# A change to a kernel

A Trainium2 kernel in raw Bass. Each change is traced through the code before it is run; then its result is given, and at the end why.

## The inputs

From the reference program:

~~~python
D_MODEL = 1024
BATCH = 1
SEQ = 128
DEPTH = 2
DEC_BATCH = 1
DEC_SEQ = 256
PAST_LEN = 128
GRID_W = 64
CHUNK = 128
Q_BLOCK = 128
SGU_GROUPS = 4
SGU_WIDTH = 256
MLA_HEADS = 4
MLA_Q_LORA = 256
MLA_KV_LORA = 128
MLA_NOPE = 64
MLA_ROPE = 32
MLA_V = 64
NA_HEADS = 4
NA_HEAD_DIM = 64
NA_WIN_ROWS = 8
NA_WIN_COLS = 16
DIFF_HEADS = 4
DIFF_QK_DIM = 64
DIFF_V_DIM = 2 * DIFF_QK_DIM
N_BRANCHES = 4
PEER_HEADS = 8
PEER_N_KEYS = 128
PEER_N_EXPERTS = PEER_N_KEYS * PEER_N_KEYS
PEER_KEY_DIM = 256
PEER_TOPK = 16
PEER_TOKEN_BLOCK = 128
ROPE_THETA = 10000.0
LN_EPS = 1e-6
NEG_BIG = -1e30
DEEPNORM_ALPHA = (2 * DEPTH) ** 0.25
DEEPNORM_BETA = (8 * DEPTH) ** -0.25
SPLITS = (SGU_WIDTH, SGU_WIDTH,
          MLA_Q_LORA, MLA_KV_LORA, MLA_ROPE,
          NA_HEADS * NA_HEAD_DIM, NA_HEADS * NA_HEAD_DIM, NA_HEADS * NA_HEAD_DIM,
          DIFF_HEADS * 2 * DIFF_QK_DIM, DIFF_HEADS * 2 * DIFF_QK_DIM, DIFF_HEADS * DIFF_V_DIM)
IN_WIDTH = sum(SPLITS)
~~~

The reference program's inputs, by name, type and shape:

~~~text
x_prompt: float32 [1, 128, 1024]
x_sample: float32 [1, 256, 1024]
cache_mla_ckv: float32 [1, 2, 128, 128]
cache_mla_krope: float32 [1, 2, 128, 32]
cache_na_k: float32 [1, 2, 128, 4, 64]
cache_na_v: float32 [1, 2, 128, 4, 64]
cache_diff_k: float32 [1, 2, 128, 4, 128]
cache_diff_v: float32 [1, 2, 128, 4, 128]
c: float32 [1, 1024]
c_ctx: float32 [1024]
w_mod: float32 [2, 1024, 6144]
b_mod: float32 [2, 6144]
w_in: float32 [2, 1024, 3232]
sgu_norm_g: float32 [2, 256]
sgu_w: float32 [2, 4, 128, 128]
sgu_b: float32 [2, 4, 128]
mla_q_norm_g: float32 [2, 256]
mla_w_uq: float32 [2, 256, 384]
mla_kv_norm_g: float32 [2, 128]
mla_w_ukv: float32 [2, 128, 512]
na_rpb: float32 [2, 4, 15, 31]
diff_lambda_q1: float32 [2, 64]
diff_lambda_k1: float32 [2, 64]
diff_lambda_q2: float32 [2, 64]
diff_lambda_k2: float32 [2, 64]
diff_norm_g: float32 [2, 128]
w_branch_a: float32 [2, 256, 1024]
w_branch_b: float32 [2, 256, 1024]
w_branch_c: float32 [2, 256, 1024]
w_branch_d: float32 [2, 512, 1024]
w_gate: float32 [2, 1024, 4096]
b_gate: float32 [2, 4096]
w_out: float32 [2, 1024, 1024]
ln1_g: float32 [2, 1024]
ln1_b: float32 [2, 1024]
peer_w_q: float32 [2, 1024, 2048]
peer_subkeys: float32 [2, 8, 2, 128, 128]
peer_u: float32 [2, 16384, 1024]
peer_v: float32 [2, 16384, 1024]
ln2_g: float32 [2, 1024]
ln2_b: float32 [2, 1024]
~~~

## The kernel

This version passes the check below. Parts that the changes do not touch are left out, as marked.

~~~python
from contextlib import ExitStack
import math
import numpy as np
import concourse.bass as bass
from concourse import mybir
F32 = mybir.dt.float32
I32 = mybir.dt.int32
U32 = mybir.dt.uint32
ALU = mybir.AluOpType
ACT = mybir.ActivationFunctionType
AX = mybir.AxisListType
P = 128
D = 1024
KD = D // P
DEPTH = 2
NT = 3
GRID_W = 64
EPS = 1e-6
ALPHA = (2 * DEPTH) ** 0.25
HEADS = 4
NOPE, ROPE, MV = 64, 32, 64
MQK = NOPE + ROPE
NA_D = 64
DQK, DV = 64, 128
PH, TOPK, NKEYS = 8, 16, 128
NEXP = NKEYS * NKEYS
KSEL = PH * TOPK
NEG_BIG = -1e30
LOWEST = -3.0e38
IN_W = 3232
AU, AV, CQ, CKV, KR, NQ, NK, NV, DQ, DK, DVO = 0, 256, 512, 768, 896, 928, 1184, 1440, 1696, 2208, 2720
C_CKV, C_KR, C_NK, C_NV, C_DK, C_DV, C_W = 0, 128, 160, 416, 672, 1184, 1696
OUT_A, OUT_B, OUT_C, OUT_D = 0, 256, 512, 768
# ... lines 34 to 36 left out
W_SLOT = 4 * 512
W_RING = 3
TT_FIRST = [0, 3, 7, 11]
B_NQ, B_NK, B_DQ, B_DK, TT_BLOCKS = 3, 5, 7, 11, 15
TT_SRC = [[CQ, CQ + 128, CKV], [NQ, NQ + 128, NK, NK + 128],
          [DQ + 128 * i for i in range(4)], [DK + 128 * i for i in range(4)]]
TT_CACHE = {0: [(2, C_CKV)], 1: [(2, C_NK), (3, C_NK + 128)], 3: [(i, C_DK + 128 * i) for i in range(4)]}
BRANCH_K = [2, 2, 2, 4]
HEAD_LAG = 2
P_BUFS = 6
S_UQ, S_UKV, S_SW, S_W = 0, 768, 1280, 1792
STAGES = [(0, (0,)), (0, (1, 2)), (1, (0,)), (1, (1, 2))]
LATENT, CONTEXT = (1, 3), (0, 2)
EXPERT_TILES = [(0, 0), (0, 1), (0, 2), (1, 0), (1, 1), (1, 2)]
TILE_NO = {lt: n for n, lt in enumerate(EXPERT_TILES)}
PAIR = 2
STEPS = KSEL // PAIR
ALL_STEPS = STEPS * len(EXPERT_TILES)
ALL_EXPERTS = PAIR * ALL_STEPS
LAG_GELU, LAG_WTS, LAG_DIAG, LAG_SUM = 1, 2, 3, 4
V_LAG = 6
SMALL = 8
TIGHT = (0, 3)
U_SMALL, V_SMALL, U_MORE, V_MORE = 4, 7, 5, 3
RINGS = U_SMALL + V_SMALL
MORE_AT = 15232
SHARE = [2, 4, 4, 2, 4, 4]
def by_vector(e):
    k, every = e % KSEL, SHARE[e // KSEL]
    return k >= 2 * LAG_SUM and k % every == every - 1
# ... lines 67 to 70 left out
def sums_before(e, vector):
    return sum(by_vector(i) == vector for i in range(e))
def row_slots(small, more, first_small, first_more):
    slot, use, before, last = [], [], [], {}
    for e in range(ALL_EXPERTS):
        n, k = e // KSEL, e % KSEL
        names = [first_small + i for i in range(small)] + ([first_more + i for i in range(more)] if n not in TIGHT else [])
        s = names[k % len(names)]
        slot.append(s)
        use.append(1 + sum(1 for x in slot[:-1] if x == s))
        before.append(last.get(s))
        last[s] = e
    return slot, use, before
U_SLOT, U_USE, U_BEFORE = row_slots(U_SMALL, U_MORE, 0, RINGS)
V_SLOT, V_USE, V_BEFORE = row_slots(V_SMALL, V_MORE, U_SMALL, RINGS + U_MORE)
M_BANKS = 6
HEAD_GROUPS = 2
HG = PH // HEAD_GROUPS
TOPK_PIECES = 15
BEST_PIECE = 11
def spread(ap, axis, n):
    shape = list(ap.shape)
    shape[axis] = n
    return ap.broadcast_to(shape)
def heads_of(m):
    return [(i, kind, h) for kind in "BCD" for i in range(len(STAGES[m][1])) for h in range(HEADS)]
def head_step(m, w):
    heads = heads_of(m)
    scores = [("s", m, w, n) for n in range(2 if heads[w][1] == "D" else 1)] if w < len(heads) else []
    pt = [("pt", m, w - HEAD_LAG)] if 0 <= w - HEAD_LAG < len(heads) else []
    o = [("o", m, w - HEAD_LAG - 1)] if w > HEAD_LAG else []
    return scores, pt + o
# ... lines 103 to 115 left out
def gates_first(m):
    return [("gate", m, 0, n) for n in range(4)]
def middle_order(m):
    heads = heads_of(m)
    per = len(heads) // 3
    for w in range(len(heads) + HEAD_LAG + 1):
        p = min(w // per, 2)
        i = w - p * per
        scores, rest = head_step(m, w)
        if i == 0:
# ... lines 126 to 129 left out
            for n, x in enumerate(late):
                share[wait + n * (steps - wait) // len(late)].append(x)
        yield from scores
        yield from share[i]
        yield from rest
def mod_stage(l):
    return CONTEXT[l]
def modt(l, j):
    return ("modt", mod_stage(l), j, l)
def mod_by_vector(l, j):
    return 4 <= j < (12 if l == 0 else 10)
def mod_items(l, parts):
    out, parts = [], list(parts)
    for n, j in enumerate(parts):
        if mod_by_vector(l, j):
            out += [("macc", mod_stage(l), j, k, l) for k in range(2)] + [modt(l, j)]
        else:
            out += [("mod", mod_stage(l), j, l)] + ([modt(l, parts[n - 1])] if n else [])
    return out if mod_by_vector(l, parts[-1]) else out + [modt(l, parts[-1])]
def stage_items(m):
    l, tiles = STAGES[m]
    T = len(tiles)
    blocks = T + (m in LATENT)
    out = [("begin", m)]
    if m in CONTEXT:
        out += mod_items(l, range(4))
    out += [("hT", m, i, q) for i in range(T) for q in range(2)]
    for j in range(7):
        out += [("proj", m, j, i) for i in range(T)]
        if m in CONTEXT and j < 6:
            out += mod_items(l, [4 + j])
    out += [("norms", m)] + gates_first(m)
    out += [("sgu", m, i) for i in range(T)]
    out += [("tt", m, i, g) for i in range(blocks) for g in range(4) if i < T or g in TT_CACHE]
    out += [("mq", m, i) for i in range(T)]
    out += [("kv", m, b) for b in range(blocks)]
    out += [("mqt", m, i) for i in range(T)]
    out += [("mkt", m, b) for b in range(blocks)]
    out += list(middle_order(m)) + [("outs", m)] + branch_items(m, 3)
    out += [("mix", m, j, i) for j in range(2) for i in range(T)]
    for i in range(T):
        out += [("ln1", m, i)] + [("h2T", m, i, q) for q in range(2)]
    out += [("h2", m, i, q) for i in range(T) for q in range(2)]
    for c in range(16):
        out.append(("pq", m, c))
        if m in CONTEXT and c == 3:
            out += mod_items(l, [10]) + mod_items(l, [11])
    out += [("ps", m, i, q) for i in range(T) for q in range(4)]
    out += [("topk", m, i, g, n) for i in range(T) for g in range(HEAD_GROUPS) for n in range(TOPK_PIECES)]
    return out
WORK = [x for m in range(len(STAGES)) for x in stage_items(m)]
PLACE = {x: n for n, x in enumerate(WORK)}
def cost(x):
    T = len(STAGES[x[1]][1])
    return {"mod": 7, "modt": 1, "macc": 6, "hT": 1, "proj": 7, "norms": 12 * T, "gate": 1.8 * T, "sgu": 1, "tt": 1,
            "mq": 2, "kv": 1, "mqt": 1, "mkt": 1, "s": 1.5, "pt": 1, "o": 1, "ot": 1, "br": 0.6 * T, "outs": 8, "gb": 1.5,
            "mix": 7, "ln1": 9, "h2T": 2, "h2": 1, "pq": 1.8 * T, "ps": 1, "topk": 2.5}.get(x[0], 0)
def deal(first, last, steps):
    total = sum(cost(x) for x in WORK[first:last])
    out, done, n = [], 0.0, first
    for i in range(len(steps)):
        while n < last and done < total * (i + 1) / len(steps):
            done += cost(WORK[n])
            n += 1
        out.append(n)
    return out
def schedule():
    at = [0] * (ALL_STEPS + LAG_SUM)
    begin = [PLACE[("begin", m)] for m in range(4)] + [len(WORK)]
    spare = 12
    for m in CONTEXT:
        lo = STEPS * TILE_NO[(STAGES[m][0], 0)]
        start = LAG_SUM if m else 0
        body = range(lo + start, lo + STEPS)
        first = begin[m + 1] if m else PLACE[("topk", m, 0, 1, 2)]
        for n in range(lo, lo + start):
            at[n] = begin[m + 1]
        for n, place in zip(body, deal(first, PLACE[("topk", m + 1, 0, 0, 0)], body)):
            at[n] = place
        first, last = PLACE[("topk", m + 1, 0, 1, 2)], begin[min(m + 3, 4)]
        body = range(lo + STEPS, lo + 3 * STEPS - spare if m == 0 else lo + STEPS + 20)
        for n, place in zip(body, deal(first, last, body)):
            at[n] = place
        for n in range(body.stop, lo + 3 * STEPS + LAG_SUM):
            at[n] = last
    assert at == sorted(at)
    return at
def finish_items(n):
    return [("fsum", n)] + [("fg", n, q) for q in range(2)] + [("fin", n)] + [("fl", n, q) for q in range(4)]
def program():
    at, g, out = schedule(), 0, []
    for place in range(len(WORK) + 1):
        while g < len(at) and at[g] <= place:
            out.append(("step", g))
            if g >= STEPS and g % STEPS == LAG_SUM - 1:
                out += finish_items(g // STEPS - 1)
            g += 1
        out += WORK[place:place + 1]
    return out
PROGRAM = program()
EXPERT_WORK = ("step", "fsum", "fg", "fin", "fl")
FIXED_BY = {"proj": "a", "gate": "a", "sgu": "v", "mq": "v", "kv": "a", "mqt": "v", "mkt": "a", "pt": "a", "ot": "a",
# ... lines 232 to 246 left out
NO_PSUM = ("begin", "macc", "norms", "outs", "ln1_rows", "ln1", "topk", "step", "fsum", "fin")
ITEMS = [x for x in PROGRAM if x[0] not in NO_PSUM]
INDEX = {x: n for n, x in enumerate(ITEMS)}
EVAC_BY = [evacuator(x) for x in ITEMS]
EVAC_COUNT = []
# ... lines 252 to 255 left out
ROWS = [x[1:] for x in WORK if x[0] == "s"]
ROW_NO = {x: n for n, x in enumerate(ROWS)}
LOCAL = {x: n - ROW_NO[(x[0], 0, 0)] for n, x in enumerate(ROWS)}
D_HEADS = [x for x in ROWS if heads_of(x[0])[x[1]][1] == "D" and x[2] == 0]
C_HEADS = [x for x in ROWS if heads_of(x[0])[x[1]][1] == "C" and x[0] in LATENT]
SLOTS = []
for _x in WORK:
# ... lines 263 to 267 left out
    elif _x[0] == "proj" and _x[3] == 0:
        SLOTS += [("in", _m, _x[2], k) for k in range(2)]
    elif _x[0] == "sgu" and _x[2] == 0:
        SLOTS += [("small", _m)]
    elif _x[0] == "gate" and _x[3] % 4 == 0:
        SLOTS += [("gate", _m, _x[2], _x[3] // 4, k) for k in range(2)]
    elif _x[0] == "br" and _x[3] % 4 == 0:
        SLOTS += [("branch", _m, _x[2], _x[3] // 4)]
    elif _x[0] == "mix" and _x[3] == 0:
        SLOTS += [("out", _m, _x[2], k) for k in range(2)]
    elif _x[0] == "pq" and _x[2] % 4 == 0:
        SLOTS += [("pq", _m, _x[2] // 4, k) for k in range(2)]
    elif _x[0] == "ps" and _x[2:] == (0, 0):
        SLOTS += [("sub", _m)]
SLOT_OF = {s: n for n, s in enumerate(SLOTS)}
def last_item(s):
    m, T = s[1], len(STAGES[s[1]][1])
    if s[0] == "mod":
        return ("modt" if mod_by_vector(s[2], s[3]) else "mod", m, s[3], s[2])
    if s[0] == "in":
        return ("proj", m, s[2], T - 1)
    if s[0] == "small":
        return ("kv", m, T - 1 + (m in LATENT))
    if s[0] == "gate":
        return ("gate", m, s[2], 4 * s[3] + 3)
    if s[0] == "branch":
        return ("br", m, s[2], 4 * s[3] + 3)
    if s[0] == "out":
        return ("mix", m, s[2], T - 1)
    if s[0] == "pq":
        return ("pq", m, 4 * s[2] + 3)
    return ("ps", m, T - 1, 3)
PACK = ([("mod", j, k) for j in range(12) for k in range(2)] + [("in", j, k) for j in range(7) for k in range(2)] + [("small",)]
        + [("gate", b, h, k) for b in range(4) for h in range(2) for k in range(2)]
        + [("branch", b, h) for b in range(4) for h in range(2)] + [("out", j, k) for j in range(2) for k in range(2)]
        + [("pq", j, k) for j in range(4) for k in range(2)] + [("sub",)])
PACK_OF = {s: n for n, s in enumerate(PACK)}
def slot_width(s):
    if s[0] == "small":
        return S_W
    if s[0] == "branch":
        return BRANCH_K[s[2]] * 512
    if s[0] == "in":
        return 4 * min(512, IN_W - 512 * s[2])
    return W_SLOT
class Views:
    def __init__(self, work, words, T):
        latent = T == 2
        N, blocks = T * P, T + latent
        keys = blocks * P
        at = [0]
        def take(n):
            at[0] += n
            return at[0] - n
        def region(o, n):
            assert o + n <= words
            return work[:, o:o + n]
        self.T, self.N, self.blocks = T, N, blocks
        self.hT = region(take(KD * N), KD * N).rearrange("p (k n) -> p k n", k=KD)
# ... lines 327 to 362 left out
            self.PB = [region(o + P * r, P) for r in range(P_BUFS)]
            o = take(2 * P)
            self.PT = [region(o + P * r, P).rearrange("p (b n) -> p b n", b=1) for r in range(2)]
        self.outT = [region(o, n * N).rearrange("p (k n) -> p k n", k=n) for o, n in zip(outT, BRANCH_K)]
        self.xn = region(to, T * D).rearrange("p (t d) -> p t d", t=T)
        self.gains = region(po, D)
        self.ln1 = region(po + D, 2 * D)
        self.qT = region(po, 16 * N).rearrange("p (c n) -> p c n", c=16)
        end = po + 16 * N
        self.S = [region(end + 2048 * i, 2048).rearrange("p (c n) -> p c n", c=16) for i in range(T)]
        end += T * 2048
        self.cand, self.eq = region(end, 2048), region(end + 2048, 2048)
        end += 4096
        self.v16 = region(end, 256).rearrange("p (c k) -> p c k", c=16)
        self.i16f = region(end + 256, 256).rearrange("p (c k) -> p c k", c=16)
        self.best = region(end + 512, 128).rearrange("p (h k) -> p h k", h=PH)
        self.selA, self.selB = region(end + 640, 128), region(end + 768, 128)
        assert end + 896 <= MORE_AT and (latent or at[0] <= MORE_AT)
        self.end = at[0]
M_WORDS = 25952
def build(nc, a, outs):
    with ExitStack() as ctx:
        def sb(name, words, dt=F32):
            return ctx.enter_context(nc.sbuf_tensor(name, [P, words], dt))
        def sem(name):
            return ctx.enter_context(nc.semaphore(name))
        x = sb("x", NT * D)[:, :].rearrange("p (t d) -> p t d", t=NT)
# ... lines 390 to 394 left out
        wring = sb("wring", W_RING * W_SLOT)
        stat = sb("stat", 256)
        pstat = sb("pstat", 32)
        work = sb("work", M_WORDS)
# ... lines 399 to 401 left out
        experts = sb("experts", NT * KSEL, I32)
        h2a = sb("h2a", D)
        acc = sb("acc", D)
        wdiag = sb("wdiag", SMALL * P)[:, :].rearrange("p (j n) -> p j n", j=SMALL)
        dots = sb("dots", SMALL)
        acts = sb("acts", SMALL)
        wts = sb("wts", SMALL)
        ring = sb("ring", RINGS * D)
        psum = ctx.enter_context(nc.psum_tensor("psum", [P, 8, 512], F32))
        ident = consts[:, K_ID:K_ID + P]
        ones = consts[:, K_ON:K_ON + 1]
        by_size = {T: Views(work, M_WORDS, T) for T in (1, 2)}
        VIEW = [by_size[len(tiles)] for _, tiles in STAGES]
        def row(s):
            return ring[:, s * D:(s + 1) * D] if s < RINGS else work[:, MORE_AT + (s - RINGS) * D:MORE_AT + (s - RINGS + 1) * D]
        def h2_of(t):
            return h2a[:, :] if t == 0 else by_size[2].h2[:, t - 1, :]
        setup_loaded, silu_done = sem("setup_loaded"), sem("silu_done")
        psum_full, dve_evac, act_evac, probs_ready = sem("psum_full"), sem("dve_evac"), sem("act_evac"), sem("probs_ready")
        w_ready = [sem(f"w_ready{i}") for i in range(W_RING)]
        half_used = sem("half_used")
        rows_in, cache_in, bias_in, ln1_in = (sem(n) for n in ("rows_in", "cache_in", "bias_in", "ln1_in"))
        stored, y_stored = sem("stored"), sem("y_stored")
        dve_step = sem("dve_step")
        macc_ready, xn_ready, norms_ready, new_ready, kb_ready = (
            sem(n) for n in ("macc_ready", "xn_ready", "norms_ready", "new_ready", "kb_ready"))
        cols_ready = sem("cols_ready")
        lam_in, lam_out, sq_in, sq_out, psq_in, psq_out = (sem(n) for n in ("lam_in", "lam_out", "sq_in", "sq_out", "psq_in", "psq_out"))
        negmax_ready, weights_ready = sem("negmax_ready"), sem("weights_ready")
        outs_ready, merge_done, x_ready = sem("outs_ready"), sem("merge_done"), sem("x_ready")
        best_ready, gate_exp, experts_ready = sem("best_ready"), sem("gate_exp"), sem("experts_ready")
        got = [sem(f"got{i}") for i in range(RINGS + U_MORE + V_MORE)]
        dots_ready, gelu_ready, wts_ready, diags_made, rows_added, rows_acc = (
            sem(n) for n in ("dots_ready", "gelu_ready", "wts_ready", "diags_made", "rows_added", "rows_acc"))
        sums_ready, sums_free = sem("sums_ready"), sem("sums_free")
        def bank(name):
            return psum[:, INDEX[name] % M_BANKS, :]
        def full(eng, name):
            eng.wait_ge(psum_full, INDEX[name] + 1)
        def evacuated(eng, name):
            n = INDEX[name]
            eng.wait_ge({"v": dve_evac, "a": act_evac, "p": probs_ready}[EVAC_BY[n]], probs_count(name) if EVAC_BY[n] == "p" else EVAC_COUNT[n])
        def probs_count(name):
            return ROW_NO[name[1:]] + 1
        def all_evacuated(eng, names_):
            for who in "va":
                last = [n for n in names_ if EVAC_BY[INDEX[n]] == who]
                if last:
                    evacuated(eng, max(last, key=lambda n: INDEX[n]))
        def key_blocks(m):
            return list(range(VIEW[m].blocks))
        with nc.Block() as block:
            @block.sync
            def _(sp):
                for t in range(NT):
                    src = a["x_prompt"][0] if t == 0 else a["x_sample"][0, (t - 1) * P:t * P, :]
                    sp.dma_start(x[:, t, :], src).then_inc(setup_loaded, 16)
                sp.dma_start(consts[:, :], a["consts"]).then_inc(setup_loaded, 16)
                sp.dma_start(silu, a["cond"]).then_inc(setup_loaded, 16)
                for l in range(DEPTH):
                    sp.dma_start(cols[:, l, :], a["cols"][l]).then_inc(setup_loaded, 16)
                for n, s in enumerate(SLOTS):
                    if n >= W_RING:
                        before = SLOTS[n - W_RING]
                        if before[0] == "in" and before[3] == 0:
                            sp.wait_ge(half_used, 7 * before[1] + before[2] + 1)
                        else:
                            full(sp, last_item(before))
                    base, width = n % W_RING * W_SLOT, slot_width(s)
                    l, key = (s[2], (s[0],) + s[3:]) if s[0] == "mod" else (STAGES[s[1]][0], (s[0],) + s[2:])
                    sp.dma_start(wring[:, base:base + width], a["wpack"][l, PACK_OF[key], :, 0:width])\
                        .then_inc(w_ready[n % W_RING], 16)
                for n, (l, t) in enumerate(EXPERT_TILES):
                    if l == DEPTH - 1:
                        sp.wait_ge(x_ready, n + 1)
                        sp.dma_start(outs[0][0] if t == 0 else outs[1][0, (t - 1) * P:t * P, :], x[:, t, :]).then_inc(y_stored, 16)
                sp.wait_ge(y_stored, 16 * NT)
                sp.wait_ge(stored, 16 * 6 * DEPTH)
            @block.tensor
            def _(pe):
                pe.wait_ge(setup_loaded, 16 * 7)
                pe.wait_ge(silu_done, 1)
                def slot(s, k):
                    n = SLOT_OF[s]
                    pe.wait_ge(w_ready[n % W_RING], 16 * (n // W_RING + 1))
                    base, width = n % W_RING * W_SLOT, slot_width(s)
                    return wring[:, base:base + width].rearrange("p (k n) -> p k n", k=k)
                def room(name):
                    if INDEX[name] >= M_BANKS:
                        evacuated(pe, ITEMS[INDEX[name] - M_BANKS])
                    return bank(name)
                def expert_step(g):
                    p = g - LAG_SUM
                    if p < 0:
                        return
                    for e in range(PAIR * p, PAIR * (p + 1)):
                        if by_vector(e):
                            continue
                        if e % KSEL == 0 and e:
                            pe.wait_ge(sums_free, e // KSEL)
                        pe.wait_ge(got[V_SLOT[e]], 16 * V_USE[e])
                        pe.wait_ge(diags_made, SUM_NO[e] + 1)
                        for q in range(2):
                            last = nc.tensor.matmul(psum[:, 6 + q, :], wdiag[:, SUM_NO[e] % SMALL, :], row(V_SLOT[e])[:, 512 * q:512 * (q + 1)],
                                                    start=(e % KSEL == 0), stop=False)
                        last.then_inc(rows_added, 1)
# ... lines 508 to 527 left out
                for it in PROGRAM:
# ... lines 529 to 534 left out
                    T, N = v.T, v.N
# ... lines 536 to 543 left out
                    elif kind == "modt":
# ... lines 545 to 549 left out
                        else:
                            pe.wait_ge(macc_ready, 8 * it[3] + j - 3)
                        for n in range(4):
                            if not by_vector_:
# ... lines 554 to 559 left out
                    elif kind in ("hT", "h2T"):
                        i, q = it[2:]
                        out = room(it)
                        pe.wait_ge(xn_ready, 2 * sum(len(t_) for _, t_ in STAGES[:m]) + (T if kind == "h2T" else 0) + i + 1)
                        for k in range(4):
                            last = nc.tensor.transpose(out[:, k * P:(k + 1) * P], v.xn[:, i, (4 * q + k) * P:(4 * q + k + 1) * P], ident)
# ... lines 566 to 690 left out
                    elif kind == "pt":
# ... lines 692 to 694 left out
                        if what == "D":
                            pe.wait_ge(weights_ready, D_HEADS.index((m, w, 0)) + 1)
                        else:
                            pe.wait_ge(probs_ready, ROW_NO[(m, w, 0)] + 1)
# ... lines 699 to 713 left out
                            last = nc.tensor.matmul(out[:, 0:P if what == "D" else 64], v.PT[w % 2][:, b, :], val,
                                                    start=(b == 0), stop=(b == v.blocks - 1))
# ... lines 716 to 764 left out
            def _(act):
                act.wait_ge(setup_loaded, 16 * 7)
                nc.scalar.activation(silu, silu, ACT.Silu).then_inc(silu_done, 1)
                def taken(ins):
                    return ins.then_inc(act_evac, 1)
                sq, psq = [0], [0]
                def square_roots(width, scale):
                    sq[0] += 1
                    act.wait_ge(sq_in, sq[0])
                    nc.scalar.activation(stat[:, 16:16 + width], stat[:, 0:width], ACT.Sqrt,
                                         bias=consts[:, K_EPS:K_EPS + 1], scale=scale).then_inc(sq_out, 1)
                def expert_step(g):
                    p = g - LAG_GELU
                    if 0 <= p < ALL_STEPS:
                        act.wait_ge(dots_ready, PAIR * (p + 1))
                        s = PAIR * p % SMALL
                        nc.scalar.activation(acts[:, s:s + PAIR], dots[:, s:s + PAIR], ACT.Gelu).then_inc(gelu_ready, 1)
                    p = g - LAG_DIAG
                    if 0 <= p < ALL_STEPS:
                        act.wait_ge(wts_ready, p + 1)
                        for e in range(PAIR * p, PAIR * (p + 1)):
                            if by_vector(e):
                                continue
                            d = SUM_NO[e]
                            if d >= SMALL:
                                act.wait_ge(rows_added, d - SMALL + 1)
                            nc.scalar.activation(wdiag[:, d % SMALL, :], ident, ACT.Identity, scale=wts[:, e % SMALL:e % SMALL + 1])\
                                .then_inc(diags_made, 1)
# ... lines 793 to 806 left out
                def shift_scale(it, sh, sc):
                    kind, m, i, q = it
                    l, tiles = STAGES[m]
                    c = min(tiles[0], 1)
                    full(act, it)
                    evacuated(act, modt(l, 3 if kind == "hT" else 9))
                    for k in range(4):
                        n = 4 * q + k
                        last = nc.scalar.activation(VIEW[m].hT[:, n, i * P:(i + 1) * P], bank(it)[:, k * P:(k + 1) * P], ACT.Identity,
                                                    bias=modT[l][:, sh + n, c:c + 1], scale=modT[l][:, sc + n, c:c + 1])
                    taken(last)
                for it in PROGRAM:
# ... lines 819 to 824 left out
                    T, N = v.T, v.N
# ... lines 826 to 857 left out
                    elif kind == "norms":
                        square_roots(3 * T, 1.0)
                        if m in CONTEXT:
# ... lines 861 to 863 left out
                            for n, (c, width) in enumerate([(CKV, 128), (KR, 32), (NK, 256), (NV, 256), (DK, 512), (DVO, 512)]):
                                act.dma_start(outs[2 + n][l], v.proj[:, 0, c:c + width]).then_inc(stored, 16)
                    elif kind == "gate":
                        b, n = it[2:]
# ... lines 868 to 923 left out
                    elif kind == "ln1_rows":
                        full(act, ("ot", m, 3, 3))
                        act.dma_start(v.ln1, a["rows"][l:l + 1, R_L1G:R_W].broadcast_to([P, 2 * D])).then_inc(ln1_in, 16)
                    elif kind == "gb":
                        full(act, it)
# ... lines 929 to 942 left out
                    elif kind == "topk" and it[4] == BEST_PIECE:
                        t = tiles[it[2]]
                        act.wait_ge(best_ready, HEAD_GROUPS * TILE_NO[(l, t)] + it[3] + 1)
                        gt = gates[:, t * KSEL + it[3] * HG * TOPK:t * KSEL + (it[3] + 1) * HG * TOPK]
                        nc.scalar.activation(gt, gt, ACT.Exp).then_inc(gate_exp, 1)
            @block.vector
            def _(dve):
                dve.wait_ge(setup_loaded, 16 * 7)
                steps = [0]
                def step(ins):
                    steps[0] += 1
                    ins.then_inc(dve_step, 1)
                def sync():
                    dve.wait_ge(dve_step, steps[0])
                def link(ins):
                    step(ins)
                    sync()
                def taken(ins):
                    return ins.then_inc(dve_evac, 1)
                sq, psq = [0], [0]
                def roots(width):
                    sync()
                    sq[0] += 1
                    dve.sem_inc(sq_in, 1)
                    dve.wait_ge(sq_out, sq[0])
                    link(nc.vector.reciprocal(stat[:, 32:32 + width], stat[:, 16:16 + width]))
                bn = stat[:, 160:256]
                def mean_var(slot_, src, width):
                    nb = (width + 511) // 512
                    part = bn[:, 12 * (slot_ % 3):12 * (slot_ % 3) + 6 * nb]
                    for i in range(nb):
                        step(nc.vector.bn_stats(part[:, 6 * i:6 * i + 6], src[:, i * (width // nb):(i + 1) * (width // nb)]))
                    sync()
                    link(nc.vector.bn_aggr(bn[:, 36 + 2 * slot_:38 + 2 * slot_], part))
                    step(nc.vector.tensor_copy(stat[:, slot_:slot_ + 1], bn[:, 37 + 2 * slot_:38 + 2 * slot_]))
                def expert_step(g):
                    if g < ALL_STEPS:
                        l, t = EXPERT_TILES[g // STEPS]
                        if g % STEPS == 0:
                            m = [n for n, (l_, ts) in enumerate(STAGES) if l_ == l and t in ts][0]
                            evacuated(dve, ("h2", m, STAGES[m][1].index(t), 0))
                            evacuated(dve, ("h2", m, STAGES[m][1].index(t), 1))
                        for e in range(PAIR * g, PAIR * (g + 1)):
                            u = row(U_SLOT[e])
                            dve.wait_ge(got[U_SLOT[e]], 16 * U_USE[e])
                            nc.vector.tensor_tensor_reduce(u, u, h2_of(t), 1.0, 0.0, ALU.mult, ALU.add,
                                                           dots[:, e % SMALL:e % SMALL + 1]).then_inc(dots_ready, 1)
                    p = g - LAG_WTS
                    if 0 <= p < ALL_STEPS:
                        e = PAIR * p
                        s, tk = e % SMALL, EXPERT_TILES[e // KSEL][1] * KSEL + e % KSEL
                        dve.wait_ge(gelu_ready, p + 1)
                        if e >= SMALL:
                            dve.wait_ge(diags_made, sums_before(e - SMALL + PAIR, False))
                        if e >= SMALL and sums_before(e - SMALL + PAIR, True):
                            dve.wait_ge(rows_acc, sums_before(e - SMALL + PAIR, True))
                        nc.vector.tensor_tensor(wts[:, s:s + PAIR], acts[:, s:s + PAIR], gates[:, tk:tk + PAIR], ALU.mult).then_inc(wts_ready, 1)
                    p = g - LAG_SUM
                    if 0 <= p < ALL_STEPS:
                        for e in range(PAIR * p, PAIR * (p + 1)):
                            if by_vector(e):
                                add_row(e)
                def add_row(e):
                    n, w, v_row = e // KSEL, wts[:, e % SMALL:e % SMALL + 1], row(V_SLOT[e])
                    dve.wait_ge(wts_ready, e // PAIR + 1)
                    dve.wait_ge(got[V_SLOT[e]], 16 * V_USE[e])
                    if SUM_NO[e] == sums_before(KSEL * n, True):
                        if n:
                            dve.wait_ge(sums_ready, n)
                        ins = nc.vector.tensor_scalar(acc[:, :], v_row, w, None, ALU.mult)
                    else:
                        dve.wait_ge(rows_acc, SUM_NO[e])
                        ins = nc.vector.scalar_tensor_tensor(out=acc[:, :], in0=v_row, scalar=w, in1=acc[:, :], op0=ALU.mult, op1=ALU.add)
                    ins.then_inc(rows_acc, 1)
# ... lines 1017 to 1056 left out
                def normalised(m, i, k):
                    nc.vector.tensor_scalar(VIEW[m].xn[:, i, :], x[:, STAGES[m][1][i], :], bn[:, 36 + 2 * k:37 + 2 * k], stat[:, 32 + k:33 + k],
                                            ALU.subtract, ALU.mult).then_inc(xn_ready, 1)
                def shift_scale(it, sh, sc):
                    kind, m, i, q = it
                    l, tiles = STAGES[m]
                    c = min(tiles[0], 1)
                    full(dve, it)
                    evacuated(dve, modt(l, 3 if kind == "hT" else 9))
                    for k in range(4):
                        n = 4 + k
                        last = nc.vector.tensor_scalar(VIEW[m].hT[:, n, i * P:(i + 1) * P], bank(it)[:, k * P:(k + 1) * P],
                                                       modT[l][:, sc + n, c:c + 1], modT[l][:, sh + n, c:c + 1], ALU.mult, ALU.add)
                    taken(last)
                def mod_products(m, j, half, l):
                    v = VIEW[m]
                    if half == 0:
                        full(dve, modt(l, j - 1))
                    n = SLOT_OF[("mod", m, l, j, half)]
                    dve.wait_ge(w_ready[n % W_RING], 16 * (n // W_RING + 1))
                    w = wring[:, n % W_RING * W_SLOT:(n % W_RING + 1) * W_SLOT].rearrange("p (k n) -> p k n", k=4)
                    for k in range(4):
                        for c in range(2):
                            s_ = silu[:, 4 * half + k, c:c + 1]
                            if half == 0 and k == 0:
                                ins = nc.vector.tensor_scalar(v.modacc[:, c, :], w[:, k, :], s_, None, ALU.mult)
                            else:
                                dve.wait_ge(dve_step, steps[0] - 1)
                                ins = nc.vector.scalar_tensor_tensor(out=v.modacc[:, c, :], in0=w[:, k, :], scalar=s_,
                                                                     in1=v.modacc[:, c, :], op0=ALU.mult, op1=ALU.add)
                            step(ins)
                    if half == 1:
                        sync()
                        dve.sem_inc(macc_ready, 1)
                def rotate(dst, src, t, groups, half, kc, ks, hold):
                    cs = spread(consts[:, kc + (t - 1) * half:kc + t * half].unsqueeze(1), 1, groups)
                    sn = spread(consts[:, ks + (t - 1) * half:ks + t * half].unsqueeze(1), 1, groups)
                    x1, x2 = src[:, :, 0:half], src[:, :, half:2 * half]
                    bufs = [hold[:, i * groups * half:(i + 1) * groups * half].rearrange("p (g n) -> p g n", g=groups) for i in range(4)]
                    for b_, (u, w) in zip(bufs, [(x1, cs), (x2, sn), (x2, cs), (x1, sn)]):
                        step(nc.vector.tensor_tensor(b_, u, w, ALU.mult))
                    sync()
                    step(nc.vector.tensor_tensor(dst[:, :, 0:half], bufs[0], bufs[1], ALU.subtract))
                    return nc.vector.tensor_tensor(dst[:, :, half:2 * half], bufs[2], bufs[3], ALU.add)
                def norms(m):
                    v, (l, tiles) = VIEW[m], STAGES[m]
                    T = v.T
# ... lines 1104 to 1138 left out
                    if m in CONTEXT:
# ... lines 1140 to 1150 left out
                        link(nc.vector.tensor_scalar(rows[:, R_DG:R_DG + P], rows[:, R_DG:R_DG + P], cols[:, l, C_LI + 1:C_LI + 2], None, ALU.mult))
                def ln1(m, i):
                    v, (l, tiles) = VIEW[m], STAGES[m]
                    xt = x[:, tiles[i], :]
                    if i == 0:
                        dve.wait_ge(ln1_in, 16 * (m + 1))
                    mean_var(0, xt, D)
                    roots(1)
                    link(nc.vector.scalar_tensor_tensor(out=xt, in0=xt, scalar=bn[:, 36:37], in1=v.ln1[:, 0:D], op0=ALU.subtract, op1=ALU.mult))
                    link(nc.vector.scalar_tensor_tensor(out=xt, in0=xt, scalar=stat[:, 32:33], in1=v.ln1[:, D:2 * D], op0=ALU.mult, op1=ALU.add))
                    mean_var(0, xt, D)
                    roots(1)
                    normalised(m, i, 0)
# ... lines 1164 to 1183 left out
                def top_experts(m, i, g):
# ... lines 1185 to 1225 left out
                    link(nc.vector.tensor_scalar(selA, selA, cols[:, l, C_LO:C_LO + 1], None, ALU.add))
                    nc.vector.tensor_copy(experts[:, t * KSEL + n0:t * KSEL + n0 + HG * TOPK], selA).then_inc(experts_ready, 1)
                    dve.wait_ge(gate_exp, HEAD_GROUPS * TILE_NO[(l, t)] + g + 1)
                    link(nc.vector.tensor_reduce(stat[:, 0:HG], gt, AX.X, ALU.add))
                    link(nc.vector.reciprocal(stat[:, 32:32 + HG], stat[:, 0:HG]))
                    link(nc.vector.tensor_tensor(gt, gt, spread(stat[:, 32:32 + HG].unsqueeze(2), 2, TOPK), ALU.mult))
                    yield
                for l in range(DEPTH):
# ... lines 1234 to 1236 left out
                    c = cols[:, l, C_BG:C_BG + 32]
                    nc.vector.tensor_scalar(c, c, 0.5, None, ALU.mult).then_inc(cols_ready, 1)
                sync()
                choosing = {}
                for it in PROGRAM:
# ... lines 1242 to 1247 left out
                    T, N = v.T, v.N
                    if kind == "begin":
                        if l:
                            dve.wait_ge(x_ready, max(TILE_NO[(l - 1, t)] for t in tiles) + 1)
                        for i in range(T):
                            mean_var(i, x[:, tiles[i], :], D)
# ... lines 1254 to 1320 left out
                    elif kind == "s":
# ... lines 1322 to 1327 left out
                        if what == "C" and m in LATENT:
# ... lines 1329 to 1335 left out
                            evacuated(dve, it)
                            nc.vector.tensor_reduce(nm, v.nbs[:, c % 2, :], AX.X, ALU.max, negate=True).then_inc(negmax_ready, 1)
                        else:
                            link(nc.vector.tensor_reduce(nm, bank(it)[:, 0:nk], AX.X, ALU.max, negate=True))
                            nc.vector.tensor_scalar(nm, nm, (MQK if what == "B" else 64) ** -0.5, None, ALU.mult).then_inc(negmax_ready, 1)
                    elif kind == "pt":
                        w = it[2]
# ... lines 1343 to 1421 left out
            def _(pool):
                pool.wait_ge(setup_loaded, 16 * 7)
                def ask(table, e, slot):
                    at = EXPERT_TILES[e // KSEL][1] * KSEL + e % KSEL
                    index = bass.IndirectOffsetOnAxis(ap=experts[:, at:at + 1], axis=0)
                    pool.indirect_dma_start(row(slot), None, a[table], index).then_inc(got[slot], 16)
                def ask_v(e):
                    b = V_BEFORE[e]
                    if b is not None:
                        pool.wait_ge(rows_acc if by_vector(b) else rows_added, SUM_NO[b] + 1)
                    ask("peer_v", e, V_SLOT[e])
                v_next = 0
                for e in range(ALL_EXPERTS):
                    if e % (HG * TOPK) == 0:
                        if e % KSEL == 0 and e // KSEL - 1 in TIGHT:
                            for v_next in range(v_next, e):
                                ask_v(v_next)
                            v_next = e
                        pool.wait_ge(experts_ready, e // (HG * TOPK) + 1)
                    if U_BEFORE[e] is not None:
                        pool.wait_ge(dots_ready, U_BEFORE[e] + 1)
# ... lines 1443 to 1448 left out
_OUTS = [(1, 128, 1024), (1, 256, 1024), (2, 128, 128), (2, 128, 32), (2, 128, 256), (2, 128, 256), (2, 128, 512), (2, 128, 512)]
_SHAPES = [(1, 128, 1024), (1, 256, 1024), (1, 2, 128, 128), (1, 2, 128, 32), (1, 2, 128, 4, 64), (1, 2, 128, 4, 64),
           (1, 2, 128, 4, 128), (1, 2, 128, 4, 128)]
def shape_constants():
# ... lines 1453 to 1458 left out
    c[:, K_MA:K_MA + 256] = np.tile(np.where(inside, 0.0, NEG_BIG), (2, 4))
# ... lines 1460 to 1471 left out
def pack_weights(v):
    pack = np.zeros((DEPTH, len(PACK), P, W_SLOT), np.float32)
    def put(key, block):
        pack[:, PACK_OF[key], :, 0:block.shape[-1]] = block
    def rows_of(w, col, width, k0, nk):
        block = w[:, k0 * P:(k0 + nk) * P, col:col + width].reshape(DEPTH, nk, P, width)
        return block.transpose(0, 2, 1, 3).reshape(DEPTH, P, nk * width)
    for key in PACK:
        if key[0] in ("mod", "in", "out", "pq"):
# ... lines 1481 to 1516 left out
def kernel(**inputs):
    import concourse.bacc as _bacc
    from concourse.bass_utils import run_bass_kernel_spmd as _run
    nc = _bacc.Bacc("TRN2", target_bir_lowering=False, num_devices=1)
    arrays = {f"in_{n}": w for n, w in layouts({k: np.asarray(w) for k, w in inputs.items()}).items()}
    a = {n[3:]: nc.dram_tensor(n, w.shape, F32, kind="ExternalInput").ap() for n, w in arrays.items()}
    outs = [nc.dram_tensor(f"out_{i}", s, F32, kind="ExternalOutput").ap() for i, s in enumerate(_OUTS)]
    build(nc, a, outs)
    r = _run(nc, [arrays], core_ids=[0])
    return tuple(r.results[0][f"out_{i}"].reshape(s) for i, s in enumerate(_SHAPES))
~~~

## The check

Each version is built for the chip and then run in the instruction-level simulator with its race detector on. The run must end, and the outputs must be finite and agree with the reference within bounds. A version can fail by a data race, a semaphore race, a deadlock, NaN or inf, wrong values, a read of memory that it has not written, or a refusal by the build. The simulator fills memory that was never written with NaN and refuses most reads of bytes that still belong to an earlier tile.

## Change 1, to the kernel above

~~~diff
--- before.py
+++ after.py
@@ -84,7 +84,7 @@
 U_SLOT, U_USE, U_BEFORE = row_slots(U_SMALL, U_MORE, 0, RINGS)
 V_SLOT, V_USE, V_BEFORE = row_slots(V_SMALL, V_MORE, U_SMALL, RINGS + U_MORE)
 M_BANKS = 6
-HEAD_GROUPS = 2
+HEAD_GROUPS = 4
 HG = PH // HEAD_GROUPS
 TOPK_PIECES = 15
 BEST_PIECE = 11
@@ -156,8 +156,8 @@
     out += [("hT", m, i, q) for i in range(T) for q in range(2)]
     for j in range(7):
         out += [("proj", m, j, i) for i in range(T)]
-        if m in CONTEXT and j < 6:
-            out += mod_items(l, [4 + j])
+        if m in CONTEXT:
+            out += ([modt(l, 3 + j)] if j else []) + ([("macc", m, 4 + j, k, l) for k in range(2)] if j < 6 else [])
     out += [("norms", m)] + gates_first(m)
     out += [("sgu", m, i) for i in range(T)]
     out += [("tt", m, i, g) for i in range(blocks) for g in range(4) if i < T or g in TT_CACHE]
@@ -177,13 +177,24 @@
     out += [("ps", m, i, q) for i in range(T) for q in range(4)]
     out += [("topk", m, i, g, n) for i in range(T) for g in range(HEAD_GROUPS) for n in range(TOPK_PIECES)]
     return out
-WORK = [x for m in range(len(STAGES)) for x in stage_items(m)]
+def work():
+    stages = [stage_items(m) for m in range(len(STAGES))]
+    first = stages[0].index(("topk", 0, 0, 1, 0))
+    stages[0], late = stages[0][:first], stages[0][first:]
+    early = stages[1].index(("norms", 1))
+    head, stages[1] = stages[1][:early], stages[1][early:]
+    step, mixed = -(-len(late) // (len(head) - 5)), list(head[:5])
+    for n, x in enumerate(head[5:]):
+        mixed += [x] + late[step * n:step * (n + 1)]
+    assert set(late) < set(mixed)
+    return stages[0] + mixed + stages[1] + stages[2] + stages[3]
+WORK = work()
 PLACE = {x: n for n, x in enumerate(WORK)}
 def cost(x):
     T = len(STAGES[x[1]][1])
     return {"mod": 7, "modt": 1, "macc": 6, "hT": 1, "proj": 7, "norms": 12 * T, "gate": 1.8 * T, "sgu": 1, "tt": 1,
             "mq": 2, "kv": 1, "mqt": 1, "mkt": 1, "s": 1.5, "pt": 1, "o": 1, "ot": 1, "br": 0.6 * T, "outs": 8, "gb": 1.5,
-            "mix": 7, "ln1": 9, "h2T": 2, "h2": 1, "pq": 1.8 * T, "ps": 1, "topk": 2.5}.get(x[0], 0)
+            "mix": 7, "ln1": 9, "h2T": 2, "h2": 1, "pq": 1.8 * T, "ps": 1, "topk": 5 / HEAD_GROUPS}.get(x[0], 0)
 def deal(first, last, steps):
     total = sum(cost(x) for x in WORK[first:last])
     out, done, n = [], 0.0, first
@@ -201,7 +212,7 @@
         lo = STEPS * TILE_NO[(STAGES[m][0], 0)]
         start = LAG_SUM if m else 0
         body = range(lo + start, lo + STEPS)
-        first = begin[m + 1] if m else PLACE[("topk", m, 0, 1, 2)]
+        first = begin[m + 1] if m else PLACE[("topk", m, 0, 1, 3)]
         for n in range(lo, lo + start):
             at[n] = begin[m + 1]
         for n, place in zip(body, deal(first, PLACE[("topk", m + 1, 0, 0, 0)], body)):
@@ -280,6 +291,15 @@
     elif _x[0] == "ps" and _x[2:] == (0, 0):
         SLOTS += [("sub", _m)]
 SLOT_OF = {s: n for n, s in enumerate(SLOTS)}
+HEAD_SLOTS = W_RING + RINGS * D // W_SLOT
+HEAD_LAST = max(n for n, s in enumerate(SLOTS) if s[1] == 0)
+W_PLACE, W_USE, W_BEFORE, _last = [], [], [], {}
+for _n, _s in enumerate(SLOTS):
+    _p = _n % (HEAD_SLOTS if _n <= HEAD_LAST else W_RING)
+    W_PLACE.append(_p)
+    W_USE.append(1 + W_PLACE[:-1].count(_p))
+    W_BEFORE.append(_last.get(_p))
+    _last[_p] = _n
 def last_item(s):
     m, T = s[1], len(STAGES[s[1]][1])
     if s[0] == "mod":
@@ -311,7 +331,7 @@
         return 4 * min(512, IN_W - 512 * s[2])
     return W_SLOT
 class Views:
-    def __init__(self, work, words, T):
+    def __init__(self, work, words, T, under):
         latent = T == 2
         N, blocks = T * P, T + latent
         keys = blocks * P
@@ -369,15 +389,17 @@
         self.ln1 = region(po + D, 2 * D)
         self.qT = region(po, 16 * N).rearrange("p (c n) -> p c n", c=16)
         end = po + 16 * N
-        self.S = [region(end + 2048 * i, 2048).rearrange("p (c n) -> p c n", c=16) for i in range(T)]
-        end += T * 2048
-        self.cand, self.eq = region(end, 2048), region(end + 2048, 2048)
-        end += 4096
-        self.v16 = region(end, 256).rearrange("p (c k) -> p c k", c=16)
-        self.i16f = region(end + 256, 256).rearrange("p (c k) -> p c k", c=16)
-        self.best = region(end + 512, 128).rearrange("p (h k) -> p h k", h=PH)
-        self.selA, self.selB = region(end + 640, 128), region(end + 768, 128)
-        assert end + 896 <= MORE_AT and (latent or at[0] <= MORE_AT)
+        scores, cands = end, end + T * 2048
+        small = cands + 2048
+        if under:
+            scores, cands, small = 19296, 21344, 14272
+        assert HG * 256 <= 1024 and (latent or at[0] <= 14272) and (under or small + 896 <= MORE_AT)
+        self.S = [region(scores + 2048 * i, 2048).rearrange("p (c n) -> p c n", c=16) for i in range(T)]
+        self.cand, self.eq = region(cands, 1024), region(cands + 1024, 1024)
+        self.v16 = region(small, 256).rearrange("p (c k) -> p c k", c=16)
+        self.i16f = region(small + 256, 256).rearrange("p (c k) -> p c k", c=16)
+        self.best = region(small + 512, 128).rearrange("p (h k) -> p h k", h=PH)
+        self.selA, self.selB = region(small + 640, 128), region(small + 768, 128)
         self.end = at[0]
 M_WORDS = 25952
 def build(nc, a, outs):
@@ -410,15 +432,19 @@
         psum = ctx.enter_context(nc.psum_tensor("psum", [P, 8, 512], F32))
         ident = consts[:, K_ID:K_ID + P]
         ones = consts[:, K_ON:K_ON + 1]
-        by_size = {T: Views(work, M_WORDS, T) for T in (1, 2)}
-        VIEW = [by_size[len(tiles)] for _, tiles in STAGES]
+        VIEW = [Views(work, M_WORDS, len(tiles), m == 0) for m, (_, tiles) in enumerate(STAGES)]
         def row(s):
             return ring[:, s * D:(s + 1) * D] if s < RINGS else work[:, MORE_AT + (s - RINGS) * D:MORE_AT + (s - RINGS + 1) * D]
+        def weights(n, width):
+            p = W_PLACE[n]
+            if p < W_RING:
+                return wring[:, p * W_SLOT:p * W_SLOT + width]
+            return ring[:, (p - W_RING) * W_SLOT:(p - W_RING) * W_SLOT + width]
         def h2_of(t):
-            return h2a[:, :] if t == 0 else by_size[2].h2[:, t - 1, :]
+            return h2a[:, :] if t == 0 else VIEW[LATENT[0]].h2[:, t - 1, :]
         setup_loaded, silu_done = sem("setup_loaded"), sem("silu_done")
         psum_full, dve_evac, act_evac, probs_ready = sem("psum_full"), sem("dve_evac"), sem("act_evac"), sem("probs_ready")
-        w_ready = [sem(f"w_ready{i}") for i in range(W_RING)]
+        w_ready = [sem(f"w_ready{i}") for i in range(HEAD_SLOTS)]
         half_used = sem("half_used")
         rows_in, cache_in, bias_in, ln1_in = (sem(n) for n in ("rows_in", "cache_in", "bias_in", "ln1_in"))
         stored, y_stored = sem("stored"), sem("y_stored")
@@ -461,16 +487,17 @@
                 for l in range(DEPTH):
                     sp.dma_start(cols[:, l, :], a["cols"][l]).then_inc(setup_loaded, 16)
                 for n, s in enumerate(SLOTS):
-                    if n >= W_RING:
-                        before = SLOTS[n - W_RING]
+                    if W_BEFORE[n] is not None:
+                        before = SLOTS[W_BEFORE[n]]
                         if before[0] == "in" and before[3] == 0:
                             sp.wait_ge(half_used, 7 * before[1] + before[2] + 1)
+                        elif before[0] == "mod" and mod_by_vector(before[2], before[3]):
+                            sp.wait_ge(macc_ready, 8 * before[2] + before[3] - 3)
                         else:
                             full(sp, last_item(before))
-                    base, width = n % W_RING * W_SLOT, slot_width(s)
+                    width = slot_width(s)
                     l, key = (s[2], (s[0],) + s[3:]) if s[0] == "mod" else (STAGES[s[1]][0], (s[0],) + s[2:])
-                    sp.dma_start(wring[:, base:base + width], a["wpack"][l, PACK_OF[key], :, 0:width])\
-                        .then_inc(w_ready[n % W_RING], 16)
+                    sp.dma_start(weights(n, width), a["wpack"][l, PACK_OF[key], :, 0:width]).then_inc(w_ready[W_PLACE[n]], 16)
                 for n, (l, t) in enumerate(EXPERT_TILES):
                     if l == DEPTH - 1:
                         sp.wait_ge(x_ready, n + 1)
@@ -483,9 +510,8 @@
                 pe.wait_ge(silu_done, 1)
                 def slot(s, k):
                     n = SLOT_OF[s]
-                    pe.wait_ge(w_ready[n % W_RING], 16 * (n // W_RING + 1))
-                    base, width = n % W_RING * W_SLOT, slot_width(s)
-                    return wring[:, base:base + width].rearrange("p (k n) -> p k n", k=k)
+                    pe.wait_ge(w_ready[W_PLACE[n]], 16 * W_USE[n])
+                    return weights(n, slot_width(s)).rearrange("p (k n) -> p k n", k=k)
                 def room(name):
                     if INDEX[name] >= M_BANKS:
                         evacuated(pe, ITEMS[INDEX[name] - M_BANKS])
@@ -976,6 +1002,11 @@
                     link(nc.vector.bn_aggr(bn[:, 36 + 2 * slot_:38 + 2 * slot_], part))
                     step(nc.vector.tensor_copy(stat[:, slot_:slot_ + 1], bn[:, 37 + 2 * slot_:38 + 2 * slot_]))
                 def expert_step(g):
+                    p = g - LAG_SUM
+                    if 0 <= p < ALL_STEPS:
+                        for e in range(PAIR * p, PAIR * (p + 1)):
+                            if by_vector(e):
+                                add_row(e)
                     if g < ALL_STEPS:
                         l, t = EXPERT_TILES[g // STEPS]
                         if g % STEPS == 0:
@@ -997,11 +1028,6 @@
                         if e >= SMALL and sums_before(e - SMALL + PAIR, True):
                             dve.wait_ge(rows_acc, sums_before(e - SMALL + PAIR, True))
                         nc.vector.tensor_tensor(wts[:, s:s + PAIR], acts[:, s:s + PAIR], gates[:, tk:tk + PAIR], ALU.mult).then_inc(wts_ready, 1)
-                    p = g - LAG_SUM
-                    if 0 <= p < ALL_STEPS:
-                        for e in range(PAIR * p, PAIR * (p + 1)):
-                            if by_vector(e):
-                                add_row(e)
                 def add_row(e):
                     n, w, v_row = e // KSEL, wts[:, e % SMALL:e % SMALL + 1], row(V_SLOT[e])
                     dve.wait_ge(wts_ready, e // PAIR + 1)
@@ -1073,8 +1099,8 @@
                     if half == 0:
                         full(dve, modt(l, j - 1))
                     n = SLOT_OF[("mod", m, l, j, half)]
-                    dve.wait_ge(w_ready[n % W_RING], 16 * (n // W_RING + 1))
-                    w = wring[:, n % W_RING * W_SLOT:(n % W_RING + 1) * W_SLOT].rearrange("p (k n) -> p k n", k=4)
+                    dve.wait_ge(w_ready[W_PLACE[n]], 16 * W_USE[n])
+                    w = weights(n, W_SLOT).rearrange("p (k n) -> p k n", k=4)
                     for k in range(4):
                         for c in range(2):
                             s_ = silu[:, 4 * half + k, c:c + 1]
~~~

### Trace

Step 1, the hunks in order.
- `HEAD_GROUPS = 4`: HG falls from 4 to 2. It touches topk items, `experts_ready`, `best_ready` and `gate_exp` counts, and the pool's 32-index groups.
- `stage_items`: `modt(l, 3 + j)` now follows proj j, and the `macc` pair for 4+j comes after it.
- `work()`: the topk groups 1 to 3 of stage 0 move among stage 1's proj items.
- `cost` and `schedule`: topk costs 5/4, and the first step is dealt from topk(0,0,1,3).
- `W_PLACE`, `W_USE`, `W_BEFORE`: stage 0 weights use 8 places, five of them in `ring`.
- `Views(..., under)`: stage 0 moves S to 19296, cand to 21344 and the small arrays to 14272. cand and eq shrink to 1024 words each.
- `VIEW` is built per stage, with `weights()`, `h2_of` and 8 `w_ready` semaphores.
- SP: releases by `W_BEFORE`, and `macc_ready` frees vector mod slots.
- PE `slot` and DVE `mod_products` use the new place and count.
- `expert_step`: `add_row` moves to the front.

Step 2, the mod order. Can `modacc` be overwritten while PE still reads it? Half 0 has `full(dve, modt(l, j - 1))`. The stream is proj0, macc4, proj1, modt4, macc5, up to macc9, proj6, modt9. For macc4, modt(l,3) ends `mod_items(l, range(4))`. For macc5, modt4 stands just ahead in PROGRAM. Part 10 waits for modt9, now placed before `norms`. PE takes modt4 at `macc_ready` 8*0+4-3 = 1, the first `sem_inc`. Each wait points backwards in program order, so no cycle arises. Whether `norms` writes over `modacc` while modt9 is still read depends on omitted Views and `norms` lines.

Step 3, the weight places. `HEAD_SLOTS = 3 + 11*1024//2048 = 8`, and places 3 to 7 cover ring words 0 to 10239 of 11264, so no bound is crossed. The counts of stage 0 are mod 24, in 14, small 1, gate 16, branch 8, out 4, pq 8 and sub 1, which is 76, so `HEAD_LAST` is 75. Trips: n=0 has place 0, use 1 and no predecessor. n=8 has place 0, use 2, before 0. n=75 has place 3, before 67. n=76 has place 1, before 73. n=77 has place 2, before 74. n=78 has place 0, before 72. n=79 has place 1, before 76. `W_USE` counts uses of that place alone, so `16 * W_USE[n]` matches what `w_ready[W_PLACE[n]]` receives. The next load of a place waits for the previous consumer, which waited for the previous full count. Thus two DMAs never fill one semaphore together, the hazard the Trainium skill's DMA page warns of.

Step 4, the release of vector mod slots. Could SP free half 1 too early? `macc_ready` is raised only after `sync()` at half 1, so every product has completed and both halves are read. Value check: l=0 j=4 gives 1, j=11 gives 8; l=1 j=4 gives 9, j=9 gives 14. The order of increments is the same.

Would the three-place ring of stage 2 block? Name the slots in0k0=a, in0k1=a+1, mod4 halves a+2 and a+3, in1 a+4 and a+5. Slot a+3 waits for half_used of a; a+4 waits for proj 0; a+5 waits for macc4, which needs only a+2, a+3 and modt3. The old `full(modt4)` would have stood behind proj1 here, and the new branch removes that cycle.

Step 5, gathers onto ring bytes that held weights. The sub slot n=75 sits at place 3, ring rows 0 and 1, and the first U gather writes row 0. The pool waits `experts_ready` >= 1, raised at the end of topk(0,0,0). PE reads its earlier weights before ps in order, DVE reads the vector mod halves in `mod_products` before its topk pieces, and loads for rows 0 to 9 had landed because their consumers waited. That covers the older places. Whether group 0 waits for all four ps items, or only those it needs, lies in omitted `top_experts` and evacuation lines; it stays an open dependence. Stage 1 loads use places 0 to 2 only, so SP never writes the ring again.

Step 6, the mixing. Late items number 3*15 = 45. Stage 1's head is begin, 4 hT and 14 proj, 19 in all, so step is ceil(45/14) = 4. First trip: proj then late 0 to 3. The last late item, 44, follows the 12th proj. Nothing is lost, as the assert also says. `stat` is used by begin before the first late item, and by each group's linked tail in one DVE piece, so no other DVE item comes between its lines.

Step 7, does a step need an expert not yet chosen? Step 16 handles e=32 and needs group 1. From topk(0,0,1,3), late items cost 42*1.25 = 52.5 and 11 proj cost 77, so all groups end at about 130. Stage 1 totals about 570 or more over 64 steps, near 9 per step, so step 16 falls near 153 or later. Group 1 ends near 36, about step 3, so the pool's pause at e=32 ends long before step 16. For tile 1, step 80 is the 17th of 116 steps over some 580, at about 85; group 1 ends near 16. Step 128 falls past 300, while all stage 1 topk ends near 129. Tile 3 starts at begin[3], after stage 2's topk. The last 20 steps that `deal` places put e=544 at the 17th share of 129, behind group 1's 16. No deadlock is found.

Step 8, memory under stage 1. The small arrays take 14272 to 15167, below MORE_AT 15232. S takes 19296 to 21343, cand and eq 21344 to 23391, inside 25952. Extra expert rows run from 15232 to 23423 and overlap S and cand. Can they arrive early? Tile 0 is in `TIGHT`; tile 1's first U gather, e=128, waits `experts_ready` >= 128//32+1 = 5, after all four stage 0 groups on DVE. This closes it. Whether stage 1's proj, xn or cache loads touch those ranges depends on omitted Views and load lines. `HG * 256` = 512 fits 1024, though cand's indexing is in omitted lines.

Step 9, `add_row` first. At step g it adds p=g-4, whose `wts` were made at step p+2 = g-2. V rows and `rows_acc` waits are kept. A tile's first vector add has k>=8, so it comes after the finish items at g%64==3, and `sums_ready` is still waited. Moving it earlier satisfies the `rows_acc` wait of `wts` sooner.

Step 10, weighing. No printed line yields a fault. The riskiest new access is the first gather onto ring rows that held the sub weights, closed by `pool.wait_ge(experts_ready, e // (HG * TOPK) + 1)` as far as printed lines go. What remains is overlap in omitted layout lines, which could show as a data race or as wrong values, and the open dependence of step 5. The forecast is a pass.

Verdict before the run: it passes the check (chance of passing: 70 in 100).

### Result

The version passed the check. It also gave the right result on a Trainium2 chip.

## Why change 1 passed

A near version deadlocked:

~~~text
DeadlockException: Deadlock detected!
simulate(): machine quiescent with 24 timeline(s) still parked — deadlock:
  Core 0: SP waits for PE, PE waits for SP.
  Core 0: SP is stuck at I-334 (DMACopy, kernel.py:498): psum_full (Sem102) is 426 and must be >= 428. PE I-3822 (Matmult, kernel.py:604) would add 1, but comes 3 instructions after I-3819, where PE is stuck; 429 more instructions would add to it.
  Core 0: PE is stuck at I-3819 (Matmult, kernel.py:604): w_ready0 (Sem106) is 496 and must be >= 512. SP I-334 (DMACopy, kernel.py:498) would add 16, but SP is stuck at it; 38 more instructions would add to it.
[cut]
~~~

From that version to this one:

~~~diff
--- before.py
+++ after.py
@@ -492,4 +492,6 @@
                         if before[0] == "in" and before[3] == 0:
                             sp.wait_ge(half_used, 7 * before[1] + before[2] + 1)
+                        elif before[0] == "mod" and mod_by_vector(before[2], before[3]):
+                            sp.wait_ge(macc_ready, 8 * before[2] + before[3] - 3)
                         else:
                             full(sp, last_item(before))
~~~

The place closest to breaking is the three-place weight ring in stage 2, where the change moves `modt` 4 behind proj 1. By the printed counts, stage 0 takes slots 0 to 75, stage 1 takes 76 to 127, and stage 2 starts at 128. Its first eight slots are mod 0 to 3, so in0 is 136 and 137, mod4 is 138 and 139, and in1 is 140 and 141.

Slot 141 is the 32nd use of place 0, so PE needs 16*32 = 512. Its `W_BEFORE` is 138, a mod4 half. The near version waits there with `full(sp, last_item(before))`, that is for `modt` 4, which PE issues only after proj 1, and proj 1 needs slot 141.

The message shows this cycle: `w_ready0` is 496 and must be >= 512, and `psum_full` is 426 and must be >= 428. Proj 1 would give 427 and `modt` 4 would give 428. The message does not name the items; the counts identify them.

`sp.wait_ge(macc_ready, 8 * before[2] + before[3] - 3)` needs only the vector products, which read 138 and 139. The rule comes from the code: a load may not wait for work queued behind its own consumer. The earlier kernel issued `modt` 4 before proj 1, through `mod_items(l, [4 + j])`.

The trace in hindsight. The forecast was right, and step 4 decided it: it lists a to a+5 and finds that the old `full(modt4)` "would have stood behind proj1", the very cycle of the near run. 

Step 10 ranks the ring gather as riskiest, but the shown failure lay in step 4's place. Steps 2, 5 and 8 leave doubts on left-out lines (`norms`, `top_experts`, Views), and step 6 assumes the group tail is one piece of `top_experts`. The pass settles these for the simulator, and the right result on the chip agrees with it. Step 7's totals are estimates, since some items are not printed.

To carry over. When a change moves a consumer later in one engine's program order, recheck every buffer release that waits for that consumer: list the slots of the short ring, and confirm that no load waits for work queued behind the instruction which needs that load.
